# A change to a kernel

A Trainium2 kernel in Tile. Each change is traced through the code before it is run; then its result is given, and at the end why.

## The inputs

From the reference program:

~~~python
D_MODEL = 1024
BATCH = 1
SEQ = 1024
DEPTH = 2
HEAD_DIM = 64
N_HEADS_A = D_MODEL // (2 * HEAD_DIM)
N_HEADS_B = D_MODEL // (2 * HEAD_DIM)
N_HEADS_C = D_MODEL // (2 * HEAD_DIM)
A_WIDTH = N_HEADS_A * HEAD_DIM
B_WIDTH = N_HEADS_B * HEAD_DIM
HYB_IN = 3 * A_WIDTH + 3 * B_WIDTH + N_HEADS_B
DIFF_QK = 2 * N_HEADS_C * HEAD_DIM
DIFF_V = N_HEADS_C * 2 * HEAD_DIM
D_FF = 2816
CONV_WIDTH = 3
ROPE_THETA = 10000.0
DILATED_PATTERNS = ((128, 1), (512, 4), (2048, 16))
BLOCK_Q = 128
NORM_EPS = 1e-6
SUBLN_EPS = 1e-5
N_EVEN = (DEPTH + 1) // 2
N_ODD = DEPTH // 2
kernel_name = "hybrid_dilated_fox_diffattn_convglu"
_drawn_inputs = setup_inputs
def setup_inputs(seed: int = 0) -> dict:
    key = jax.random.key(seed)
    ks = jax.random.split(key, 20)
    nrm = lambda k, shape, fan_in: jax.random.normal(k, shape, jnp.float32) * fan_in ** -0.5
    return {
        "x": jax.random.normal(ks[0], (BATCH, SEQ, D_MODEL), jnp.float32),
        "attn_norm": 1.0 + 0.02 * jax.random.normal(ks[1], (DEPTH, D_MODEL), jnp.float32),
        "ffn_norm": 1.0 + 0.02 * jax.random.normal(ks[2], (DEPTH, D_MODEL), jnp.float32),
        "final_norm": 1.0 + 0.02 * jax.random.normal(ks[3], (D_MODEL,), jnp.float32),
        "hyb_w_in": nrm(ks[4], (N_EVEN, D_MODEL, HYB_IN), D_MODEL),
        "hyb_b_f": 2.0 + 0.5 * jax.random.normal(ks[5], (N_EVEN, N_HEADS_B), jnp.float32),
        "hyb_w_out": nrm(ks[6], (N_EVEN, A_WIDTH + B_WIDTH, D_MODEL), A_WIDTH + B_WIDTH),
        "diff_w_qkv": nrm(ks[7], (N_ODD, D_MODEL, 2 * DIFF_QK + DIFF_V), D_MODEL),
        "diff_lambda": 0.1 * jax.random.normal(ks[8], (N_ODD, 4, HEAD_DIM), jnp.float32),
        "diff_subln": 1.0 + 0.02 * jax.random.normal(ks[9], (N_ODD, 2 * HEAD_DIM), jnp.float32),
        "diff_w_out": nrm(ks[10], (N_ODD, DIFF_V, D_MODEL), DIFF_V),
        "ffn_w_up": nrm(ks[11], (DEPTH, D_MODEL, 2 * D_FF), D_MODEL),
        "ffn_conv_w": nrm(ks[12], (DEPTH, CONV_WIDTH, D_FF), CONV_WIDTH),
        "ffn_conv_b": 0.01 * jax.random.normal(ks[13], (DEPTH, D_FF), jnp.float32),
        "ffn_w_down": nrm(ks[14], (DEPTH, D_FF, D_MODEL), D_FF),
    }
def setup_inputs(seed=0):
    import zlib
    import numpy as np
    out = dict(_drawn_inputs(seed))
    spreads = {}
    factors = {'final_norm': 9.043, 'diff_subln': 13.402, 'ffn_conv_b': 7.332}
    for name, (base, spread) in spreads.items():
        noise = np.random.default_rng([zlib.crc32(name.encode()), seed]).standard_normal(out[name].shape)
        drawn = base * np.exp(spread * noise) if base else spread * noise
        out[name] = __import__('jax').numpy.asarray(drawn.astype(out[name].dtype))
    for name, factor in factors.items():
        out[name] = (out[name] * factor).astype(out[name].dtype)
    return out
~~~

## The kernel

This version passes the check below. Parts that the changes do not touch are left out, as marked.

~~~python
import math
from contextlib import ExitStack
import numpy as np
import concourse.bass as bass
import concourse.tile as tile
from concourse import mybir
from concourse._compat import with_exitstack
F32 = mybir.dt.float32
F32R = mybir.dt.float32r
BF16 = mybir.dt.bfloat16
AF = mybir.ActivationFunctionType
ALU = mybir.AluOpType
AX = mybir.AxisListType
PSUM = bass.MemoryType.PSUM
DRAM = bass.MemoryType.DRAM
P = 128
T = 1024
D = 1024
NK = D // P
HT = 512
NF = 22
DFF = 2816
EPS = 1e-6
SUBEPS = 1e-5
BIG = 3.0e38
NEG = -1.0e30
LAM_INIT = 0.8 - 0.6 * math.exp(-0.3 * 1)
PC = 528
def f(ap):
    return ap.bitcast(F32)
def drain(gen):
# ... lines 32 to 39 stand in the diff
        self.npj = 0
        self.wq, self.wt, self.wnext, self.wstop = [], {}, 0, 1 << 30
    def setup(self):
        nc, tc, a = self.nc, self.tc, self.a
        E = self.ctx.enter_context
        self.cp = E(tc.tile_pool(name="cp", bufs=1))
        self.big = E(tc.tile_pool(name="big", bufs=32))
        self.wp = E(tc.tile_pool(name="wp", bufs=5))
        self.dr = E(tc.tile_pool(name="dr", bufs=1, space=DRAM))
        self.banks = {"A": 2, "B": 1, "O": 1}
        pool = E(tc.tile_pool(name="ps", bufs=1, space=PSUM))
        self.pools = {t: pool for t in self.banks}
        trunk = self
        class Psum:
            @staticmethod
            def tile(shape, dt, name, tag):
                ring = trunk.pmap.get(tag, [tag])
                k = trunk.pcnt.get(tag, 0)
                trunk.pcnt[tag] = k + 1
                bank = ring[k % len(ring)]
                return trunk.pools[bank].tile(shape, dt, name=name, tag=bank, bufs=trunk.banks[bank])
        self.psp = Psum
        self.gn = self.cp.tile([P, 40], F32, name="gn")
        nc.sync.dma_start(self.gn, a["gn"])
        self.ones = self.cp.tile([P, P], F32, name="ones")
        nc.gpsimd.memset(self.ones, 1.0)
    def setup2(self):
        nc, a, cp, ap = self.nc, self.a, self.cp, self.ap
        t1, t2 = (ap.tile([P, T], F32, name="e", tag="e", bufs=self.ebufs)[:, :HT] for _ in range(2))
        self.ident = cp.tile([P, P], F32, name="ident")
        self.put(self.ident, a["ident"])
# ... lines 71 to 73 left out
        self.put(t1[:, :P], a["mqk"])
        nc.vector.tensor_copy(self.mqk, t1[:, :P])
        self.subg = cp.tile([P, 1], F32, name="subg")
        self.put(self.subg, a["subg"])
        lt, lp, ls = t2[:, :256], t2[:, 256:384].rearrange("p (a d) -> p a d", a=2), t2[:, 384:386]
        self.put(lt, a["lam"].broadcast_to([P, 256]))
# ... lines 80 to 85 left out
        nc.vector.tensor_scalar(self.nlam, self.nlam, -LAM_INIT, None, ALU.add)
        nc.vector.tensor_scalar(self.subg, self.subg, 1.0 - LAM_INIT, None, ALU.mult)
    def wadd(self, src, n):
        self.wq.append((src, n))
# ... lines 90 to 92 left out
    def wadd_made(self, make):
        self.wq.append((make, HT))
        return len(self.wq) - 1
    def wget(self, i, ahead=4):
        nc = self.nc
        while self.wnext <= min(i + ahead, len(self.wq) - 1, self.wstop):
# ... lines 99 to 120 left out
    def mm3(self, ps, wh, wl, nh, nl, first, last, **kw):
        mm = self.mm
        mm(ps, wh, nh, start=first, stop=False, **kw)
        mm(ps, wh, nl, start=False, stop=False, **kw)
        mm(ps, wl, nh, start=False, stop=last, **kw)
    def mm3v(self, ps, nh, nl, wh, wl, first, last):
        mm = self.mm
        mm(ps, nh, wh, start=first, stop=False)
        mm(ps, nh, wl, start=False, stop=False)
        mm(ps, nl, wh, start=False, stop=last)
    def split(self, hi, lo, src, scale=None):
        nc = self.nc
        if scale is None:
            nc.scalar.activation(hi, src, AF.Copy)
            nc.vector.tensor_tensor(lo, src, f(hi), ALU.subtract)
        else:
            nc.scalar.activation(hi, src, AF.Copy, scale=scale)
            nc.vector.scalar_tensor_tensor(lo, src, scale, f(hi), ALU.mult, ALU.subtract)
    def rsqrt_cols(self, pool, src, w, scale, eps, out=None):
# ... lines 140 to 143 left out
        if isinstance(eps, float):
            nc.vector.tensor_scalar(x, src, scale, eps, ALU.mult, ALU.add)
        else:
            nc.vector.scalar_tensor_tensor(x, src, scale, eps, ALU.mult, ALU.add)
# ... lines 148 to 151 left out
        nc.vector.tensor_scalar(z, z, -0.5, 1.5, ALU.mult, ALU.add)
# ... lines 153 to 157 left out
    def put(self, dst, src):
        self.nc.sync.dma_start(dst, src)
    def store(self, dst, src):
        self.nc.gpsimd.dma_start(dst, src)
    def cols_to_dram(self, pool, cols, w, row):
# ... lines 163 to 167 left out
        self.put(row.rearrange("o (b q) -> (o b) q", q=P), s[:w])
# ... lines 169 to 180 left out
    def norm_a(self, st, c, half, src, gi):
        nc = self.nc
        if gi is not None:
            g = self.gn[:, gi * 8 + c:gi * 8 + c + 1]
            st["h"][c, half] = self.big.tile([P, HT], F32R, name="nh", tag="big")
# ... lines 186 to 193 left out
    def norm_b(self, st, c, half, src, gi, sq):
        nc = self.nc
        if gi is not None:
            g = self.gn[:, gi * 8 + c:gi * 8 + c + 1]
            st["l"][c, half] = self.big.tile([P, HT], F32R, name="nl", tag="big")
            nc.vector.scalar_tensor_tensor(st["l"][c, half], src, g, f(st["h"][c, half]),
                                           ALU.mult, ALU.subtract)
        if c:
            nc.vector.tensor_tensor(st["acc"][half], st["acc"][half], sq, ALU.add)
    def norm_chunk(self, st, c, half, src, gi):
        self.norm_b(st, c, half, src, gi, self.norm_a(st, c, half, src, gi))
# ... lines 205 to 227 left out
    def g_mm(self, ps, idx, n, half, ks=range(NK)):
        for k in ks:
# ... lines 230 to 232 left out
    def out_heads(self, o, half, k):
        if k not in self.odirect:
            self.split_out(o, half, None, self.od[0][k], self.od[1][k], 0)
            return
        self.O[k, half] = (self.big.tile([P, HT], F32R, name="oh_", tag="big"),
                           self.big.tile([P, HT], F32R, name="ol_", tag="big"))
        self.split(*self.O[k, half], o)
    def split_out(self, o, half, scale, dst_h, dst_l, r):
# ... lines 241 to 243 left out
        self.split(hi, lo, o, scale)
        c = slice(half * HT, (half + 1) * HT)
        self.store(dst_h[r:r + P, c], f(hi))
        self.store(dst_l[r:r + P, c], f(lo))
# ... lines 248 to 255 left out
    def rope_b(self, ab, x2, half, scale, dst, r):
        nc, ap = self.nc, self.ap
        c = slice(half * HT, (half + 1) * HT)
        ts = []
        for tab in (self.tabs[1], self.tabs[0]):
            t = ap.tile([P, HT], F32, name="rt2", tag="rt2", bufs=2)
            nc.vector.tensor_tensor(t, x2, tab[:, c], ALU.mult)
            ts.append(t)
        for d, op in ((0, ALU.subtract), (1, ALU.add)):
            nc.vector.tensor_tensor(ab[d], ab[d], ts[d], op)
# ... lines 266 to 271 left out
    def job_rope(self, s1, s2, n, scale, dst, r):
        w1, w2 = self.wadd8(s1), self.wadd8(s2)
        def gen():
# ... lines 275 to 281 left out
        return Job(gen, 4 * 8 * 0.64)
    def job_plain(self, src, n, scale, dst, r):
        nc = self.nc
        w = self.wadd8(src)
        def gen():
# ... lines 287 to 293 left out
        return Job(gen, 2 * 8 * 0.64)
    def job_v(self, src, n, nh, dv, dst, fg=None):
# ... lines 296 to 298 left out
        def gen():
            for tb in range(8):
                ps = self.pj()
                yield from self.v_mm(ps, n, idx, N, tb)
                self.v_out(ps, n, nh, dv, dst, tb)
                if fg is not None:
                    nc.vector.scalar_tensor_tensor(self.fg[:, tb * 8:tb * 8 + 8], ps[:, 256:264],
                                                   n["rc"][:, tb:tb + 1],
                                                   self.bf[:, tb * 8:tb * 8 + 8], ALU.mult, ALU.add)
            if fg is not None:
                self.forget(self.fg)
        return Job(gen, 8 * 8 * 0.33)
    def v_mm(self, ps, n, idx, N, tb, ks=range(NK)):
        t = slice(tb % 4 * P, (tb % 4 + 1) * P)
        for k in ks:
# ... lines 314 to 318 left out
    def v_out(self, ps, n, nh, dv, dst, tb):
        di, h0 = dst
        v = self.ap.tile([P, HT], F32R, name="so_h", tag="so_h", bufs=self.sbufs).rearrange("p (h d) -> p h d", h=nh)
        self.split(v[:, :, 0:dv], v[:, :, dv:], ps[:, :256].rearrange("p (h d) -> p h d", h=nh),
                   n["rc"][:, tb:tb + 1])
        self.store(self.vd[di][h0:h0 + nh, :, tb, :].rearrange("h p d -> p h d"), f(v))
    def forget(self, z):
        nc, ap = self.nc, self.ap
        t = ap.tile([P, 64], F32, name="fg_t", bufs=1)
        lf = ap.tile([P, 64], F32, name="fg_l", bufs=1)
        nc.vector.tensor_scalar(t, z, -1.0, None, ALU.mult)
        nc.vector.tensor_tensor(t, t, z, ALU.min)
        nc.scalar.activation(t, t, AF.Exp)
        nc.scalar.activation(t, t, AF.Ln, bias=1.0)
        nc.vector.scalar_tensor_tensor(lf, z, 0.0, t, ALU.min, ALU.subtract)
        pre = ap.tile([P, 64], F32, name="fg_p", bufs=1)
        nc.gpsimd.memset(pre[:, 0:8], 0.0)
        for tb in range(1, 8):
            nc.vector.tensor_tensor(pre[:, tb * 8:tb * 8 + 8], pre[:, tb * 8 - 8:tb * 8],
                                    lf[:, tb * 8 - 8:tb * 8], ALU.add)
        ps = self.small()
        self.mm(ps[:, :64], self.tri, lf, start=True, stop=False)
        self.mm(ps[:, :64], self.ones, pre, start=False, stop=True)
        cs = t
        nc.vector.tensor_copy(cs, ps[:, :64])
        pt = self.small()
        self.flipped(pt[:64, :P], cs, self.ident)
        s = ap.tile([64, P], F32, name="fg_s", bufs=1)
        nc.scalar.activation(s, pt[:64, :P], AF.Copy)
        self.cd = self.dr.tile([8, 8, P], F32, name="cd")
        self.put(self.cd.rearrange("a b q -> (a b) q"), s)
    def job_load(self, O, k, after):
        def gen():
            for half in range(2):
                c = slice(half * HT, (half + 1) * HT)
# ... lines 354 to 371 stand in the diff
                        wh, wl = self.wget(idx[m])
                        s = slice(i * P, (i + 1) * P)
# ... lines 374 to 380 stand in the diff
            ev.append((R - at["cl"], 0, i, u.load, 0.0, 0.0))
            for r in range(4):
                ev.append((R + r, 1, i, *u.rows[r]))
                for g, x in enumerate(u.tr[r]):
                    ev.append((R + r + at["ct"] + 0.5 * g, 3, i, *x))
                if r % 2:
                    for g, x in enumerate(u.pv[r // 2]):
                        ev.append((R + r + at["cp"] + 0.5 * g, 4, i, *x))
            R += 4
            e = R - 1 + at["cp"] + 0.5 * (len(u.pv[1]) - 1)
            late = [0.02, 0.04, 0.06] if u.fast else [at["cf1"], at["cf2"], at["cf3"]] if u.fin else []
            for dt, fn in zip(late, u.fin):
                ev.append((e + dt, 5, i, fn, 0.0, 0.3))
            ev.append((e + (late[-1] if late else 0.0), 6, i, lambda: None, 0.0, 0.0))
        return ev
    pinned = (5,)
    def weave(self, ev, jobs, deadline, margin):
        ev.sort(key=lambda e: (e[0], e[1]))
        ftotal = sum(j.cost for j in jobs)
        C, L, c, l, first = [], [], 0.0, 0.0, {}
        for k, e in enumerate(ev):
            if e[1] == 0:
                first[e[2]] = k
            c += e[4]
            l += e[5]
            C.append(c)
            L.append(l)
        pts = [(0, 0.0)]
        for u, nj in sorted(deadline.items()):
            pts.append((first[u - margin], sum(j.cost for j in jobs[:nj])))
        pts.append((len(ev) - 1, ftotal))
# ... lines 412 to 417 left out
        st = {"job": 0, "gen": None, "done": 0.0}
        fins = set()
        lastq = max(k for k, e in enumerate(ev) if e[1] == 1)
        def fill(upto, final=False):
            while st["done"] < upto and st["job"] < len(jobs):
                jb = jobs[st["job"]]
                if st["gen"] is None:
                    if jb.after is not None and jb.after not in fins and not final:
                        return
                    st["gen"] = jb.gen()
                try:
                    st["done"] += next(st["gen"])
                except StopIteration:
                    st["job"] += 1
                    st["gen"] = None
        for k, (tm, kind, i, fn, cost, load) in enumerate(ev):
            if kind == 0 and i in deadline:
                while st["job"] < deadline[i]:
# ... lines 436 to 441 left out
            if kind == 6:
                fins.add(i)
# ... lines 444 to 447 left out
        assert st["job"] == len(jobs), (st["job"], len(jobs))
    def load_k(self, comps):
        ks = self.ap.tile([P, T], F32R, name="KS", tag="KS", bufs=self.kbufs)
        o = 0
        for h, l, r, n in comps:
            for src, b in ((h, 0), (l, 64)):
                self.put(f(ks[b + o:b + o + n]), src[r:r + n, :])
            o += n
        return ks
    def load_q(self, comps, half):
        c = slice(half * HT, (half + 1) * HT)
        qss = []
        for comp in comps:
            both = [self.ap.tile([P, HT], F32R, name=x, tag=x, bufs=self.qbufs) for x in ("QS", "QL")]
            for t, part in zip(both, (0, 1)):
                for b in (0, 64):
                    o = b
                    for x in comp:
                        self.put(f(t[o:o + x[3]]), x[part][x[2]:x[2] + x[3], c])
                        o += x[3]
            qss.append(both)
        return qss
    def scores(self, d, ks, q, i4, k0, w, diag):
        mm = self.mm
        qi = slice(i4 * P, (i4 + 1) * P)
        mm(d[:, :w], q[0][:, qi], ks[:, k0:k0 + w], start=True, stop=False)
        mm(d[:, :w], q[1][:, qi], ks[:, k0:k0 + w], start=False, stop=diag is None)
# ... lines 475 to 477 left out
    def logits(self, ks, q, i4, W, in1, mask, e, out):
        init = BIG
        for k0, w in [(0, 384), (384, 256)] if W == 640 else [(k, min(W - k, HT)) for k in range(0, W, HT)]:
            last = k0 + w == W
            d = self.psp.tile([P, HT], F32, name="D", tag="D")
            self.scores(d, ks, q, i4, k0, w, (w - P, mask) if last and mask is not None else None)
            a = out if last else self.ap.tile([P, 1], F32, name="mn", tag="mn", bufs=4)
            self.nc.vector.tensor_tensor_reduce(out=e[:, k0:k0 + w], in0=d[:, :w], in1=in1(k0, w), scale=1.0,
                                                scalar=init, op0=ALU.add, op1=ALU.min, accum_out=a)
            init = a
    def flip(self, L, half, i4, g):
# ... lines 489 to 491 left out
        def fn():
# ... lines 493 to 502 left out
            self.split(ph[:, :n, r], pl[:, :n, r], t[:, :n * P].rearrange("p (j q) -> p j q", j=n))
        return fn, n * 0.11, 2 * (n * P * 0.00104 + 0.1)
    def values(self, L, V, half, p, g, mms, end):
        nb = 4 * half + 2 * p + 2
        js = range(4 * g, min(4 * g + 4, nb))
        def fn():
            if p == 0 and g == 0:
                L["o"] = self.psp.tile([P, HT], F32, name="O", tag="O")
            ph, pl = L["ph"].pop((p, g))
# ... lines 512 to 518 left out
    def unit(self, L, V, half, load, row, mms, end, npass, fin, fast=False):
# ... lines 520 to 529 left out
    def units_AB(self, h0, qrows, krows):
# ... lines 531 to 533 left out
        def mk(half, m):
            L = {"ph": {}, "e": {}}
            def load():
# ... lines 537 to 542 left out
                if half == 0:
                    v = ap.tile([P, 8, 128], F32R, name="V", tag="V", bufs=3)
                    self.put(f(v), self.vd[0][h0 + m])
                    H["v"].append(v)
                    if not isA:
                        nb = ap.tile([P, T], F32, name="ncb", tag="tab", bufs=2)
                        row = self.cd.rearrange("b h q -> h b q")[h0 + m - 8:h0 + m - 7]
                        self.put(nb.rearrange("p (b q) -> p b q", q=P), row.broadcast_to([P, 8, P]))
                        H["nb"].append(nb)
            def row(i4):
                i = 4 * half + i4
                W = (i + 1) * P
# ... lines 555 to 557 left out
                    st = ap.tile([P, 4], F32, name="st", tag="st", bufs=6)
# ... lines 559 to 571 left out
            def end(o):
# ... lines 573 to 578 left out
                nc.vector.tensor_tensor(o2[64 * m:64 * m + 64], o[:64], t, ALU.add)
# ... lines 580 to 583 left out
    def units_C(self, hd, qC, kC, fast=False):
        nc = self.nc
        H = {}
        def mk(half):
            L = {"ph": {}, "e": {}}
            def load():
# ... lines 590 to 596 left out
                self.put(f(v), self.vd[1][hd, :, 4 * half:4 * half + 4, :])
                H["v"].append(v)
                L["l"] = ap.tile([P, 2, 4], F32, name="ls", tag="ls", bufs=3)
            def row(i4):
                W = (4 * half + i4 + 1) * P
                def fn():
                    ap = self.ap
                    nm = ap.tile([P, 2], F32, name="nm", tag="nm", bufs=6)
                    e = [ap.tile([P, T], F32, name="e", tag="e", bufs=self.ebufs) for _ in range(2)]
# ... lines 606 to 617 left out
                    nc.vector.scalar_tensor_tensor(e[0][:, :W], e[1][:, :W], c[:, 1:2], e[0][:, :W],
                                                   ALU.mult, ALU.add)
# ... lines 620 to 627 left out
                ra = L["ra"] = self.ap.tile([P, HT], F32, name="Ra", tag="Ra", bufs=1)
                nc.scalar.activation(ra, o, AF.Copy)
            fin = [lambda: self.fin_C1(L), lambda: self.fin_C2(hd, half, L, fast),
                   lambda: self.fin_C3(hd, half, L)]
            return self.unit(L, lambda j: H["v"][j // 4][:, j % 4], half, load, row, mms, end, 3, fin, fast)
        return [mk(half) for half in range(2)]
    def fin_C1(self, L):
        nc, l1 = self.nc, L["l"][:, 0]
        pt = self.small()
        pr = self.ap.tile([P, 4], F32, name="pr", tag="pr", bufs=2)
        for tb in range(4):
            s = slice(tb * P, (tb + 1) * P)
            self.flipped(pt[:, s], L["ra"][:, s], self.ident)
        for tb in range(4):
            s = slice(tb * P, (tb + 1) * P)
            nc.scalar.activation(pt[:, s], pt[:, s], AF.Square, accum_out=pr[:, tb:tb + 1])
        ep = self.ap.tile([P, 8], F32, name="ep", tag="ep", bufs=2)[:, :4]
        nc.vector.scalar_tensor_tensor(ep, l1, SUBEPS, l1, ALU.mult, ALU.mult)
        L["r"] = self.rsqrt_cols(self.ap, pr, 4, 1.0 / P, ep)
    def fin_C2(self, hd, half, L, fast):
        ap = self.ap
        if fast:
            ri = self.spread(L["r"], ap, ("rt2", 2))
        else:
            row = self.dr.tile([1, HT], F32, name=f"sr{hd}_{half}")
            self.cols_to_dram(ap, L["r"], 4, row)
            ri = ap.tile([P, HT], F32, name="rt2", tag="rt2", bufs=2)
            self.put(ri, row.broadcast_to([P, HT]))
        L["ri"] = ri
    def fin_C3(self, hd, half, L):
# ... lines 658 to 664 stand in the diff
        src = {"1": a["wgate"], "2": a["wup"]}
        def raw(fc, name):
            if (fc, name) not in R:
                tag, bufs = ("sc", self.nsc) if (fc, name) == (0, "12") else ("wq", self.nwq)
                t = R[fc, name] = self.fp.tile([P, HT], F32, name="wq", tag=tag, bufs=bufs)
                i = int(name[1]) - 1
                self.put(t, src[name[0]][l, fc][:, i * HT:(i + 1) * HT])
            return R[fc, name]
        def sum_(dst, x, y, op):
            nc.gpsimd.tensor_tensor(dst, x, y, op)
            return dst
        def made(fc, p):
            def make():
                if p in (1, 2):
                    return raw(fc, "1%d" % p)
                if p == 6:
                    for x in ("11", "21", "22"):
                        raw(fc, x)
                    y = R[fc, "S1"] = self.fp.tile([P, HT], F32, name="wq", tag="wq", bufs=self.nwq)
                    sum_(y, R[fc, "21"], R[fc, "22"], ALU.add)
                    sum_(R[fc, "21"], R[fc, "11"], R[fc, "21"], ALU.subtract)
                    return sum_(R[fc, "11"], y, R[fc, "11"], ALU.subtract)
                if p == 7:
                    raw(fc, "12")
                    return R[fc, "21"]
                if p == 5:
                    return R[fc, "S1"]
                if p == 3:
                    return sum_(R[fc, "12"], R[fc, "12"], R[fc, "11"], ALU.subtract)
                return R[fc, "22"]
            return make
        order = self.ffn_order()
        for fc, p in order:
            if fc < self.NH and p in (1, 2):
                W[fc, p] = self.wadd(src["1"][l, fc][:, (p - 1) * HT:p * HT], HT)
            else:
                W[fc, p] = self.wadd_made(made(fc, p))
        D = {}
        for q in range(4):
            for k in range(NF):
# ... lines 705 to 719 stand in the diff
                    order.append((fc + 1, -p))
        return order
    def block_mm(self, ps, w, b):
        wh, wl = self.wget(w)
        first, last, b = b
        for k in range(4):
            s = slice(k * P, (k + 1) * P)
            self.mm3(ps, wh[:, s], wl[:, s], *b[k], first and k == 0, last and k == 3, skip_group_check=True)
    def ffn_up(self, l, plan, blocks, down):
        nc, fp = self.nc, self.fp
        cw = fp.tile([P, 4 * NF], F32, name="cw")
        self.put(cw, self.a["cw"][l])
        order, W, _ = plan
        h0, h1 = slice(0, HT), slice(HT, T)
        ps, s, g, v, late = {}, {}, {}, {}, []
        def scratch():
            return fp.tile([P, HT], F32, name="sc", tag="sc", bufs=self.nsc)
        def gate(fc):
            g[fc] = fp.tile([P, T + 2], F32, name="g", tag="g", bufs=self.ng)
# ... lines 739 to 747 stand in the diff
            first, last = p in (1, 6, 5), p in (2, 4, 3)
            if first:
# ... lines 750 to 759 stand in the diff
            elif p == 2:
                gate(fc)
                nc.scalar.activation(g[fc][:, 2:2 + HT], t, AF.Copy)
# ... lines 763 to 772 stand in the diff
                conv(fc)
            else:
                nc.vector.tensor_tensor(s[fc, 0], s[fc, 0], t, ALU.add)
                late.append(fc)
            if p == 7 and fc + 1 < self.NH:
                back(fc + 1)
        def conv(fc):
            gt, c0 = g.pop(fc), fc * 4
            x = v[fc] = fp.tile([P, T], F32, name="v", tag="v", bufs=2)
            nc.scalar.activation(x, gt[:, 0:T], AF.Identity, scale=cw[:, c0:c0 + 1], bias=cw[:, c0 + 3:c0 + 4])
            for j in (1, 2):
                nc.vector.scalar_tensor_tensor(x, gt[:, j:j + T], cw[:, c0 + j:c0 + j + 1], x,
                                               ALU.mult, ALU.add)
            silu = nc.scalar.activation(x, x, AF.Silu)
            if fc == NF - 1:
                with self.tc.issue_after(silu.ins if hasattr(silu, "ins") else silu):
                    nc.scalar.preload_act_table_set("natural_log_exp_and_others")
        def close():
            while late:
                fc = late.pop(0)
                x = v.pop(fc)
                nc.vector.tensor_tensor(x[:, h0], x[:, h0], s.pop((fc, 0)), ALU.mult)
                nc.vector.tensor_tensor(x[:, h1], x[:, h1], s.pop((fc, 3)), ALU.mult)
                self.store(self.act[l][fc], x)
        def run():
            for fc, p in rest:
                todo = bool(late)
# ... lines 800 to 809 stand in the diff
        return lead, run
    def acts(self, l):
        fp, acts = self.fp, []
        def act(i):
            while len(acts) <= min(i + 3, 4 * NF - 1):
                q, k = divmod(len(acts), NF)
                raw = fp.tile([P, HT], F32, name="ar", tag="sc", bufs=self.nsc)
                self.put(raw, self.act[l][k][:, q // 2 * HT:(q // 2 + 1) * HT])
                hi, lo = (fp.tile([P, HT], F32R, name=x, tag="bt", bufs=self.nbt) for x in ("ah", "al"))
                self.split(hi, lo, raw)
                acts.append((hi, lo))
            return acts[i]
        return act
    def ffn_down(self, l, plan, act, h, after, mid):
        nc, fp = self.nc, self.fp
        D = plan[2]
        for q in range(4):
            hf, mh = divmod(q, 2)
            ps = [self.pj(t) for t in (("A", "A", "B", "O"), ("S", "S", "Q", "Q"))[mh]]
            def put(m, c):
                t = 4 * mh + m
                o = slice(c.start - hf * HT, c.stop - hf * HT)
                nc.vector.tensor_tensor(h[t, hf][:, o], h[t, hf][:, o], ps[m][:, o], ALU.add)
                after(t, c)
            self.pmap["small"] = ["A"] if q == 3 else ["Q"]
            end = NF - 3
            for k in range(end):
                b = act(q * NF + k)
                wh, wl = self.wget(D[q, k])
                for m in range(4):
                    s = slice(m * P, (m + 1) * P)
                    self.mm3(ps[m], wh[:, s], wl[:, s], *b, k == 0, False, skip_group_check=True)
                if k == 6:
                    for m in range(4 * mh, 4 * mh + 4):
                        c = slice(hf * HT, (hf + 1) * HT)
                        h[m, hf] = fp.tile([P, HT], F32, name="h", tag="wq", bufs=self.nwq)
                        self.put(h[m, hf], self.parts[l][m][:, c])
                    if q == 2:
                        mid()
            parts = [slice(0, HT)] if q < 3 or l == 0 else [slice(0, 256), slice(256, HT)]
            tail = [(act(q * NF + k), self.wget(D[q, k])) for k in range(end, NF)]
            for c in parts:
                for m in range(4):
                    s = slice(m * P, (m + 1) * P)
                    for i, (b, (wh, wl)) in enumerate(tail):
                        self.mm3(ps[m][:, c], wh[:, s], wl[:, s], b[0][:, c], b[1][:, c], False,
                                 i == 2 and c.stop == HT, skip_group_check=True)
                    put(m, slice(c.start + hf * HT, c.stop + hf * HT))
    def token_blocks(self, st, gi, half, m, src):
        self.nc.vector.scalar_tensor_tensor(src, src, self.gn[:, gi * 8 + m:gi * 8 + m + 1],
                                            st["rb"][:, half * HT:(half + 1) * HT], ALU.mult, ALU.mult)
    def run(self):
        nc, tc, a = self.nc, self.tc, self.a
        self.setup()
        dr = self.dr
        dt = lambda name, rows, k: [dr.tile([rows, T], F32, name=f"{name}{i}") for i in range(k)]
        qA, kA = dt("qA", 256, 4), dt("kA", 256, 4)
        qB, kB = dt("qB", 512, 2), dt("kB", 512, 2)
        qC, kC = dt("qC", 512, 4), dt("kC", 512, 4)
        self.vd = [dr.tile([16, P, 8, 128], F32, name="v0"), dr.tile([8, P, 8, 256], F32, name="v1")]
        ods = [[[dr.tile([P, T], F32, name=f"od{l}{i}_{c}") for c in range(8)] for i in range(2)]
               for l in range(2)]
# ... lines 872 to 878 stand in the diff
        stF = [self.norm_new() for _ in range(2)]
        H = [None, None]
        Os = [{}, {}]
        self.odirect = (6, 7)
        cs = [slice(hf * HT, (hf + 1) * HT) for hf in range(2)]
        def out_jobs(l, w, base):
            st, gi, O = stF[l], 2 * l + 1, Os[l]
            def add(src, norm):
                def b(m, half):
                    t = f(self.big.tile([P, HT], F32R, name="rt", tag="big"))
                    self.store(t, src(m)[:, cs[half]])
                    return t
                def e(m, half, ps, t):
                    nc.vector.tensor_tensor(t, t, ps, ALU.add)
                    self.store(parts[l][m][:, cs[half]], t)
                    if norm:
                        self.norm_chunk(st, m, half, t, None)
                return b, e
            def stats():
                self.norm_cols(st, 0)
                yield 0.4
# ... lines 900 to 913 stand in the diff
            jobs = [self.job_load(O, k, last(k)) for k in range(4)]
# ... lines 915 to 922 stand in the diff
        n = stA[0]
        w = a["wqkA"]
        piece = lambda g, i: self.wadd(w[g][:, i * HT:(i + 1) * HT], HT)
        vpiece = lambda i: self.wadd(a["wvA"][0][:, i * HT:(i + 1) * HT], HT)
        w1a, w2a, v0, v1, w1b, w2b, v2, v3 = (piece(0, 0), piece(1, 0), vpiece(0), vpiece(1),
                                              piece(0, 1), piece(1, 1), vpiece(2), vpiece(3))
        J0 = [self.job_rope(w[2], w[3], n, None, kA, 0),
              self.job_rope(w[4], w[5], n, -0.125, qA, P),
              self.job_rope(w[6], w[7], n, None, kA, P),
              self.job_v(a["wvA"][1], n, 4, 64, (0, 4))]
        for g in range(2):
            w = a["wqkB"]
            J0 += [self.job_v(a["wvB0"], n, 4, 64, (0, 8), True) if g == 0 else
                   self.job_v(a["wvB1"], n, 4, 64, (0, 12))]
            for p in range(2 * g, 2 * g + 2):
                J0 += [self.job_plain(w[2 * p], n, -0.125, qB, p * P),
                       self.job_plain(w[2 * p + 1], n, None, kB, p * P)]
        J0 += out_jobs(0, a["woA"], lambda m: a["xT"][m * P:(m + 1) * P, :])
        O0 = "woA7"
        F0 = self.plan_ffn(0)
        J1 = []
        n = stA[1]
        vC0 = first_v(a["wvC"][0], 256)
        for g in range(4):
            w = a["wqkC"]
            if g:
                J1 += [self.job_v(a["wvC"][g], n, 2, P, (1, 2 * g))]
            J1 += [self.job_rope(w[4 * g], w[4 * g + 1], n, -0.125, qC, g * P),
                   self.job_rope(w[4 * g + 2], w[4 * g + 3], n, None, kC, g * P)]
        J1 += out_jobs(1, a["woC"], lambda m: hs[m])
# ... lines 953 to 961 left out
        self.od, self.O = ods[0], Os[0]
        nc.scalar.preload_act_table_set("natural_log_exp_and_others")
        self.ap = ap = es.enter_context(tc.tile_pool(name="ap0", bufs=2))
        st = n = stA[0]
# ... lines 966 to 970 left out
        for c in range(NK):
# ... lines 972 to 976 left out
            for half in range(2):
                self.norm_chunk(st, c, half, xc[:, cs[half]], 0)
            if c in (1, 3):
                self.wget([v1, w2b][c // 2], 0)
        self.put(C, a["cos"])
        self.put(S, a["sin"])
        self.setup2()
        xq = [self.pj(t) for t in ("A", "A", "B", "O")]
# ... lines 985 to 997 left out
        for half in range(2):
# ... lines 999 to 1002 left out
        for half in range(2):
            self.norm_rows(st, half, ap, ("rt2", 2))
            for t in (C, S):
                nc.vector.tensor_tensor(t[:, cs[half]], t[:, cs[half]], st["rb"][:, cs[half]], ALU.mult)
        self.tabs = (C, S)
        for half in range(2):
# ... lines 1009 to 1017 left out
        drain(J0[0].gen())
        self.Mt = ap.tile([P, T + P], F32, name="Mt", bufs=1)
        self.put(self.Mt, a["mt"])
        self.put(self.tri, a["tri"])
        self.put(self.bf, a["bf"].broadcast_to([P, 64]))
# ... lines 1023 to 1037 left out
        def channel(l, es, w7, F, after, mid):
            st, gi = stF[l], 2 * l + 1
            self.bank_pool(S=2, Q=2)
            self.bank_map(gu=["A", "S"], dn=["Q", "B", "Q"], small=["O"])
            o7 = []
            for i in range(2):
                raw = self.wp.tile([P, PC], F32, name="wr", tag="wr", bufs=self.wraw)[:, :HT]
                nc.sync.dma_start(raw, a[w7][:, i * HT:(i + 1) * HT])
                o7.append([self.big.tile([P, HT], F32R, name="o7", tag="big") for _ in range(2)])
                self.split(*o7[i], raw)
# ... lines 1048 to 1058 left out
            def bt():
                nbt[0] += 1
                return small() if nbt[0] <= 24 else self.big.tile([P, HT], F32R, name="bt", tag="big")
            def cut(p, t):
                B.setdefault(p, []).append((bt(), bt()))
                self.split(*B[p][-1], t)
# ... lines 1065 to 1067 left out
            lead(2)
            x = [wq() for _ in range(8)]
            for m in range(8):
                self.put(x[m], parts[l][m][:, cs[1]])
            for m in range(8):
                ps = self.pj("dn")
                wh, wl = (t[:, m % 4 * P:(m % 4 + 1) * P] for t in o7[m // 4])
                self.mm3(ps, wh, wl, *Os[l][7, 1], True, True)
                nc.vector.tensor_tensor(x[m], x[m], ps, ALU.add)
                self.norm_chunk(st, m, 1, x[m], None)
                self.store(parts[l][m][:, cs[1]], x[m])
            b0 = [wq() for _ in range(4)] + [f(small()) for _ in range(4)]
            for m in (0, 4, 1, 5, 2, 6, 3, 7):
                self.put(b0[m], half0[m])
            lead(2)
            self.norm_cols(st, 1)
            lead(2)
            self.norm_rows(st, 1, fp, ("sc", self.nsc))
            lead(self.nlead - 6)
            T2 = {}
            sub = ALU.subtract
            tt = nc.vector.tensor_tensor
            for k in range(4):
                for m in (k, k + 4):
                    self.token_blocks(st, gi, 1, m, x[m])
                if k % 2 == 0:
                    z = fp.tile([P, T], F32, name="v", tag="v", bufs=2)
                T2[k] = z[:, cs[k % 2]]
                tt(b0[k], x[k], b0[k], sub)
                tt(T2[k], x[k + 4], b0[k], sub)
# ... lines 1098 to 1111 stand in the diff
                cut(3, x[k + 4])
            lead(2)
            for k in range(4):
                cut(4, T2[k])
            run()
            h = H[l] = {}
            self.ffn_down(l, F, act, h, after, mid)
            return es
        st1 = stA[1]
        pend = []
        def flush():
            for m, hf, sq in pend:
                self.norm_b(st1, m, hf, H[0][m, hf], 2, sq)
            del pend[:]
        def after0(m, c):
            hf = c.start // HT
            if (m, hf) == (0, 0):
                st1["acct"] = st1["sqt"] = lambda half=0: self.fp.tile([P, HT], F32, name="sc", tag="sc",
                                                                       bufs=self.nsc)
            sq = self.norm_a(st1, m, hf, H[0][m, hf], 2)
            flush()
            pend.append((m, hf, sq))
            self.store(hs[m][:, cs[hf]], H[0][m, hf])
        def mid0():
            flush()
            self.norm_cols(st1, 0)
            self.norm_rows(st1, 0, self.fp, ("sc", self.nsc))
        es = channel(0, es, O0, F0, after0, mid0)
        flush()
        self.pmap["small"], self.pmap["gu"] = ["S"], ["A", "A", "B", "O"]
        n = stA[1]
        vq = [self.pj("gu") for _ in range(4)]
# ... lines 1144 to 1154 left out
        self.od, self.O = ods[1], Os[1]
# ... lines 1156 to 1162 left out
        self.put(C, a["cos"])
        S = n["rb"]
        for hf in range(2):
            c = cs[hf]
            nc.vector.tensor_tensor(C[:, c], C[:, c], n["rb"][:, c], ALU.mult)
            t = ap.tile([P, HT], F32, name="rt1", tag="rt1", bufs=2)
            self.put(t, a["sin"][:, c])
# ... lines 1170 to 1176 left out
        for j in J1[:2]:
            drain(j.gen())
# ... lines 1179 to 1191 left out
        def after1(m, c):
# ... lines 1193 to 1202 left out
            nc.vector.tensor_tensor(acc[hf][:, o], acc[hf][:, o], sq, ALU.add)
            if m == 7 and hf:
                self.finish(acc[hf][:, o], H[1], c)
        es = channel(1, es, O1, F1, after1, lambda: self.finish(acc[0], H[1], cs[0]))
        es.close()
    def finish(self, acc, h, c):
# ... lines 1209 to 1219 left out
        for m in range(8):
            y = f(self.big.tile([P, HT], F32R, name="y", tag="big"))[:, :n * P]
            nc.vector.scalar_tensor_tensor(y, h[m, c.start // HT][:, c.start % HT:c.start % HT + n * P],
                                           self.gn[:, 32 + m:33 + m], rp, ALU.mult, ALU.mult)
            self.put(self.out[m * P:(m + 1) * P, c], y)
# ... lines 1225 to 1239 left out
def _layout(i):
# ... lines 1241 to 1267 left out
    r["wdown"] = i["ffn_w_down"].reshape(2, NF, P, D)
    cw = np.concatenate([i["ffn_conv_w"], i["ffn_conv_b"][:, None]], axis=1)
    r["cw"] = cw.reshape(2, 4, NF, P).transpose(0, 3, 2, 1).reshape(2, P, 4 * NF)
# ... lines 1271 to 1299 left out
~~~

## The check

Each version is built for the chip and then run in the instruction-level simulator with its race detector on. The run must end, and the outputs must be finite and agree with the reference within bounds. A version can fail by a data race, a semaphore race, a deadlock, NaN or inf, wrong values, a read of memory that it has not written, or a refusal by the build. The simulator fills memory that was never written with NaN and refuses most reads of bytes that still belong to an earlier tile. Tile gives a tile its slot at its first write; tiles of one tag take their slots in the order in which the code first writes them, while other ready work may be reordered; a deadlock over slots is found when the kernel is built. The race detector takes semaphore waits and drains, with what follows from them, as order. Queue order serves between TensorE's matmuls and transposes, except in the row-tile case below; on another engine it does not order a compute instruction's write after an earlier compute instruction's read, whatever the distance. It also counts as data races, when nothing orders them, two engines on one PSUM bank and 32-partition quadrant, reads included; two matmuls from different row tiles of one tiling mode into one bank and quadrant; and two Pool instructions in which different Q7 cores both read or both write the same 16 partitions, the cores being counted from each operand's start partition. A wait on an engine's compute instruction covers its earlier compute instructions. Most reads of SBUF or PSUM bytes last written under another tensor's name are refused, padding included.

## Change 1, to the kernel above

~~~diff
--- before.py
+++ after.py
@@ -32,8 +32,8 @@
     for _ in gen:
         pass
 class Job:
-    def __init__(self, gen, cost, after=None):
-        self.gen, self.cost, self.after = gen, cost, after
+    def __init__(self, gen, cost, after=None, fetch=None):
+        self.gen, self.cost, self.after, self.fetch = gen, cost, after, fetch
 class Trunk:
     def __init__(self, ctx, tc, a, out):
         self.ctx, self.tc, self.nc, self.a, self.out = ctx, tc, tc.nc, a, out
@@ -354,18 +354,19 @@
                 O[k, half] = (self.big.tile([P, HT], F32R, name="oh_", tag="big"),
                               self.big.tile([P, HT], F32R, name="ol_", tag="big"))
                 for i in range(2):
-                    self.put(f(O[k, half][i]), self.od[i][k][:, c])
+                    self.store(f(O[k, half][i]), self.od[i][k][:, c])
             yield 0.0
         return Job(gen, 0.0, after)
     def job_out(self, w, ks, halves, O, base, evict, after, depth=5):
         idx = [self.wadd(w[m][:, ks[0] * P:(ks[-1] + 1) * P], len(ks) * P) for m in range(8)]
+        todo, nxt = [(m, half) for m in range(8) for half in halves], []
+        def fetch():
+            while todo and len(nxt) < depth:
+                nxt.append(base(*todo.pop(0)))
         def gen():
-            todo = [(m, half) for m in range(8) for half in halves]
-            nxt = [base(*todo.pop(0))]
             for m in range(8):
                 for half in halves:
-                    while todo and len(nxt) < depth:
-                        nxt.append(base(*todo.pop(0)))
+                    fetch()
                     t = nxt.pop(0)
                     ps = self.pj()
                     for i, k in enumerate(ks):
@@ -374,7 +375,7 @@
                         self.mm3(ps, wh[:, s], wl[:, s], *O[k, half], k == ks[0], k == ks[-1])
                         yield 0.64
                     evict(m, half, ps, t)
-        return Job(gen, 8 * len(halves) * len(ks) * 0.64, after)
+        return Job(gen, 8 * len(halves) * len(ks) * 0.64, after, fetch)
     def events(self, units, at):
         ev, R = [], 0
         for i, u in enumerate(units):
@@ -658,7 +659,7 @@
         nc, ra, ri = self.nc, L["ra"], L["ri"]
         nc.vector.scalar_tensor_tensor(ra, ra, self.subg, ri, ALU.mult, ALU.mult)
         self.out_heads(ra, half, hd)
-    NH = 9
+    NH = 10
     def plan_ffn(self, l):
         a, nc = self.a, self.nc
         R, W = {}, {}
@@ -705,15 +706,13 @@
                 D[q, k] = self.wadd(a["wdown"][l, k][:, (q % 2) * HT:(q % 2 + 1) * HT], HT)
         return order, W, D
     def ffn_order(self):
-        early = [(f0 + i, p) for f0 in range(0, self.NH - 1, 2) for p in (1, 2) for i in (0, 1)]
-        early += [(self.NH - 1, p) for p in (1, 2)]
-        late = early[-5:]
-        order = early[:-5]
+        early = [(f0 + i, p) for f0 in range(0, self.NH, 2) for p in (1, 2) for i in (0, 1)]
+        order, late = early[:-5], early[-5:]
         self.nlead = len(order)
-        for p in (6, 7, 5, 3, 4):
+        for p in (6, 5, 7, 3, 4):
             order += [(0, p), late.pop(0)]
         for fc in range(1, NF):
-            for p in (6, -1, 7, 5, -2, 3, 4):
+            for p in (6, -1, 5, 7, -2, 3, 4):
                 if p > 0:
                     order.append((fc, p))
                 elif fc + 1 < NF and fc + 1 >= self.NH:
@@ -739,9 +738,9 @@
             nc.vector.memset(g[fc][:, 0:2], 0.0)
         def back(fc):
             s[fc, 0] = scratch()
-            self.put(s[fc, 0], self.early[fc - 1][0])
+            self.put(s[fc, 0], self.early[fc][0])
             gate(fc)
-            self.put(g[fc][:, 2:2 + HT], self.early[fc - 1][1])
+            self.put(g[fc][:, 2:2 + HT], self.early[fc][1])
         def bank(fc, p):
             return ps[fc, {1: "a", 2: "a", 6: "b", 7: "b", 4: "b", 5: "c", 3: "c"}[p]]
         def step(fc, p):
@@ -750,10 +749,10 @@
                 ps[fc, {1: "a", 6: "b", 5: "c"}[p]] = self.pj({1: "A", 6: "S", 5: "Q"}[p])
             t = bank(fc, p)
             self.block_mm(t, W[fc, p], (first, last, blocks[p]))
-            if p in (1, 2) and 0 < fc < self.NH:
+            if p in (1, 2) and fc < self.NH:
                 x = scratch()
                 nc.scalar.activation(x, t, AF.Copy)
-                self.store(self.early[fc - 1][p - 1], x)
+                self.store(self.early[fc][p - 1], x)
             elif p == 1:
                 s[fc, 0] = scratch()
                 nc.scalar.activation(s[fc, 0], t, AF.Copy)
@@ -763,10 +762,10 @@
             elif p == 6:
                 s[fc, 2] = scratch()
                 nc.vector.tensor_tensor(s[fc, 2], s[fc, 0], t, ALU.add)
-            elif p == 7:
+            elif p == 5:
                 s[fc, 3] = scratch()
                 nc.vector.tensor_tensor(s[fc, 3], s[fc, 0], t, ALU.add)
-            elif p == 5:
+            elif p == 7:
                 nc.vector.tensor_tensor(s[fc, 3], s[fc, 3], t, ALU.add)
             elif p == 3:
                 nc.vector.tensor_tensor(g[fc][:, 2 + HT:2 + T], s[fc, 2], t, ALU.add)
@@ -800,10 +799,11 @@
                 step(fc, p)
                 if todo:
                     close()
-                if (fc, p) == (NF - 1, 5):
+                if (fc, p) == (NF - 1, 7):
                     down()
             close()
         rest = list(order)
+        back(0)
         def lead(n):
             for _ in range(n):
                 step(*rest.pop(0))
@@ -872,7 +872,7 @@
         parts = [[dr.tile([P, T], F32, name=f"hp{l}_{m}") for m in range(8)] for l in range(2)]
         hs = [dr.tile([P, T], F32, name=f"hs{m}") for m in range(8)]
         self.parts = parts
-        self.early = [[dr.tile([P, HT], F32, name=f"e{c}_{i}") for i in range(2)] for c in range(self.NH - 1)]
+        self.early = [[dr.tile([P, HT], F32, name=f"e{c}_{i}") for i in range(2)] for c in range(self.NH)]
         half0 = [dr.tile([P, HT], F32, name=f"nt{m}") for m in range(8)]
         self.act = [[dr.tile([P, T], F32, name=f"act{l}_{c}") for c in range(NF)] for l in range(2)]
         stA = [self.norm_new() for _ in range(2)]
@@ -900,14 +900,21 @@
                 self.norm_rows(st, 0, self.ap, ("rt2", 2))
                 yield 0.9
             def blocks():
-                for m in range(8):
-                    t = f(self.big.tile([P, HT], F32R, name="t0", tag="big"))
-                    self.put(t, parts[l][m][:, cs[0]])
-                    self.token_blocks(st, gi, 0, m, t)
-                    self.store(half0[m], t)
-                    st["h"][m, 0], st["l"][m, 0] = (self.big.tile([P, HT], F32R, name=x, tag="big")
-                                                    for x in ("nh", "nl"))
-                    self.split(st["h"][m, 0], st["l"][m, 0], t)
+                ts = []
+                for m in range(10):
+                    if m < 8:
+                        t = f(self.big.tile([P, HT], F32R, name="t0", tag="big"))
+                        self.put(t, parts[l][m][:, cs[0]])
+                        ts.append(t)
+                    if m == 0:
+                        rest.fetch()
+                    if 0 < m < 9:
+                        self.token_blocks(st, gi, 0, m - 1, ts[m - 1])
+                        self.store(half0[m - 1], ts[m - 1])
+                    if m > 1:
+                        hl = (self.big.tile([P, HT], F32R, name=x, tag="big") for x in ("nh", "nl"))
+                        st["h"][m - 2, 0], st["l"][m - 2, 0] = hl
+                        self.split(st["h"][m - 2, 0], st["l"][m - 2, 0], ts[m - 2])
                 yield 0.0
             last = lambda k: 4 * k + 3 if l == 0 else 2 * k + 1
             part = lambda m: parts[l][m]
@@ -915,8 +922,9 @@
             jobs += [self.job_out(w, [0, 1, 2, 3], [0, 1], O, *add(base, False), last(3))]
             jobs += [self.job_load(O, k, last(k)) for k in range(4, 6)]
             jobs += [self.job_out(w, [4, 5, 6, 7], [0], O, *add(part, True), 29 if l == 0 else 13)]
+            rest = self.job_out(w, [4, 5, 6], [1], O, *add(part, False), 27 if l == 0 else 14, 3)
             jobs += [Job(stats, 1.3), Job(blocks, 0.0)]
-            jobs += [self.job_out(w, [4, 5, 6], [1], O, *add(part, False), 27 if l == 0 else 14, 3)]
+            jobs += [rest]
             return jobs
         def first_v(src, N):
             return [self.wadd(src[:, i * 2 * N:(i + 1) * 2 * N], 2 * N) for i in range(4)]
@@ -1098,14 +1106,14 @@
                 cut(6, T2[k])
             lead(2)
             for k in range(4):
-                tt(x[k], x[k + 4], x[k], sub)
-                cut(7, x[k])
+                cut(5, b0[k])
             self.wstop = F[1][1, 6]
             lead(2)
             for k in range(4):
                 tt(T2[k], b0[k + 4], T2[k], sub)
             for k in range(4):
-                cut(5, b0[k])
+                tt(x[k], x[k + 4], x[k], sub)
+                cut(7, x[k])
             self.wstop = 1 << 30
             lead(2)
             for k in range(4):
~~~

### Trace

1. The diff, hunk by hunk.
 - `Job` gains a `fetch` attribute.
 - `job_load` moves its reads of `self.od` from the sync queue (`put`) to the gpsimd queue (`store`). Destinations are `big` slots.
 - `job_out` lifts `todo` and `nxt` out of `gen` and offers `fetch`; the Job carries it.
 - `NH` goes from 9 to 10.
 - `ffn_order` builds pairs up to NH and runs 6, 5, 7, 3, 4 in place of 6, 7, 5, 3, 4.
 - `back` indexes `self.early[fc]` instead of `self.early[fc - 1]`.
 - `step` stores the p = 1, 2 results of fc = 0 to `early` too.
 - `step` exchanges which of products 5 and 7 creates `s[fc, 3]`.
 - `run` triggers `down()` at (21, 7); `back(0)` is added in the body of `ffn_up`.
 - `self.early` gets NH pairs of DRAM tiles.
 - `blocks` is staged over ten trips and calls `rest.fetch()`; `rest` is created ahead of the stats and blocks jobs.
 - In `channel`, cut 5 comes before cut 7.

2. `job_load` on gpsimd. Source `self.od[i][k][:, c]` is F32 DRAM and `f(O[k, half][i])` is an F32 view, so no cast takes place. Could the read overtake the stores in `split_out`? Both touch a DRAM tile, and Tile orders the read after the write by semaphore. The Trainium skill's DMA page says that two DMAs on one queue are not ordered by the queue, so that wait is what counts, and tile tracking supplies it. Closed.

3. `fetch`. For a depth 5 job with 16 pairs, the old code popped one and then filled to 5; the new first `fetch()` fills `nxt` to 5. The same tiles are made in the same order. For `rest`, depth 3 and halves [1], `blocks` makes three `rt` tiles at m = 0; the later `gen` finds `len(nxt)` equal to 3 and goes on by one per trip. The source is `parts[l][m][:, cs[1]]` for m = 0, 1, 2, written by `evict` in the first `job_out` (halves [0, 1]), an earlier job in the list. The `rest` closure variable is bound before any generator runs. Its `wadd` calls still follow those of the [4, 5, 6, 7] job, since stats and blocks add no weights. Closed.

4. Slots of `big` (32) in `blocks`. Visible live tiles: `O[4..7, 1]` take 8, prefetched `rt` 3, `nh` and `nl` up to 16.
 - At m = 2, t0, t1 and t2 exist and one pair is made: 8 + 3 + 3 + 2 = 16.
 - At m = 7, t5 to t7 and six pairs: 8 + 3 + 3 + 12 = 26.
 - At m = 9, t7 and eight pairs: 8 + 3 + 1 + 16 = 28.
 The accumulators' pool is in lines left out, but four slots of headroom remain on the printed tiles. The index arithmetic covers chunks 0 to 7 for load, multiply (m - 1) and split (m - 2). `half0` is stored after the multiply and the split only reads. No fault shown.

5. `ffn_order`. `early` has 5 × 4 = 20 entries. The first 15 go to `order`, ending in (6,2) preceded by (7,1); the last five are (7,2), (8,1), (9,1), (8,2), (9,2). `nlead` is 15. `channel` takes 2 + 2 + 2 + (15 - 6) = 15. The next pairs are (0,6),(7,2); (0,5),(8,1); (0,7),(9,1); (0,3),(8,2); then `run` starts with (0,4),(9,2). Before these, the cuts supply blocks 6, 5, 7, 3, 4 in that order. The counts agree.

6. PSUM accumulation with 5 ahead of 7. Bank b starts at 6, goes on at 7 and ends at 4; bank c starts at 5 and ends at 3. Both orders hold. Old `s[fc,3]` was s0 + (M6 + M7) + M5; new is s0 + M5, then + (M6 + M7) from bank b. The sum is the same. `g` second half is s2 + (M5 + M3), unchanged. The b and c banks come from separate tags S and Q, so no start flag clears the other's bits.

7. Weights. `made` for 6 writes S1; 5 returns S1; 7 loads "12" and returns "21"; 3 uses "12" and "11". With 5 before 7, "12" is still loaded before 3. Closed.

8. Cuts. `cut(5, b0[k])` reads `b0[0..3]`, which neither the T2 nor the x subtraction alters. Cut 7 still follows `tt(x[k], x[k + 4], x[k], sub)`. The T2 update, which ends the use of `b0[k + 4]`, still sits before the third group of eight `bt` tiles, so the ring is demanded in the same pattern as before. Closed.

9. `self.early` size and indices. NH = 10 pairs, fc 0 to 9, and `back(fc + 1)` under `p == 7 and fc + 1 < self.NH` reaches 9 at most. (9,2) is stored right after (0,4), while `back(9)` comes at (8,7). `back(1)` comes at (0,7), after (1,2) in the leading 15. So for fc ≥ 1 every read follows its write.

10. `back(0)`. Who writes `e0_0` and `e0_1` before it? The line stands after `rest = list(order)` at the indentation of the body of `ffn_up`; the preceding `close()` ends `run`. So it executes while `ffn_up` is being called, before `return lead, run`. Its body is `self.put(s[fc, 0], self.early[fc][0])` and `self.put(g[fc][:, 2:2 + HT], self.early[fc][1])`.
 The only printed writer is `self.store(self.early[fc][p - 1], x)` in `step`. `step` is a local function reached only through `lead` and `run`, both called after `ffn_up` has returned. `rest` still holds (0,1) and (0,2) at that moment.

11. Can the tracker reverse this? The reads of `e0_0` and `e0_1` are traced before the stores of (0,1) and (0,2), so the later stores become write-after-read and must wait for the reads. Reordering of ready work cannot put them first. In the call for l = 0 the two DRAM tiles have no earlier writer under their names: `early` is made once in `run`, as fresh tiles of `dr`. Both `put` reads therefore take bytes that were never written. This closes on the failure.

12. Aftermath, were the read allowed. The NaN fill would go into `s[0,0]` and `g[0]`, then through `s[0,2] = s[0,0] + t` into outputs. In layer 1, the same line would bring back layer 0's values. Both are later than the unwritten read itself.

13. Weighing. The queue move, the prefetch, the new order of 5 and 7, the cuts and the slot counts hold on the printed lines. `back(0)` fails on every schedule, because program order puts the read ahead of the only writer. NaN in the outputs would be its consequence, so the first failure expected is the read of never-written DRAM in `e0_0` or `e0_1`.

Verdict before the run: it reads memory that it has not written, or goes out of bounds (chance of passing: 3 in 100).

### Result

The version produced NaN or inf.

~~~text
NonfiniteError: e0_0_151 has 65536 nan elements, 100%
~~~

## Trying a fix

Steps 10 and 11 found this. The message's `e0_0` is `self.early[0][0]`, and its 65536 NaN elements are 128 × 512, the whole tile: `back(0)` reads it while (0,1) is still in `rest`. The recall must follow (0,2) and precede (0,6).

~~~diff
--- before.py
+++ after.py
@@ -748,4 +748,6 @@
             if first:
                 ps[fc, {1: "a", 6: "b", 5: "c"}[p]] = self.pj({1: "A", 6: "S", 5: "Q"}[p])
+            if (fc, p) == (0, 6):
+                back(0)
             t = bank(fc, p)
             self.block_mm(t, W[fc, p], (first, last, blocks[p]))
@@ -804,5 +806,4 @@
             close()
         rest = list(order)
-        back(0)
         def lead(n):
             for _ in range(n):
~~~

Both stores of chunk 0 lie among the fifteen leading steps, so the read at (0,6) is traced after them and waits for them. `s[0, 0]` and `g[0]` now exist before product 6 first uses them, in both layers. They take their `sc` and `g` slots later than in the version that was built, and before `back(1)`. What remains is a changed slot order in `sc`, whose size is not printed, or a hidden fault behind the NaN. Chance of passing: 85 in 100.

The patched version passed the check.

The pass confirms the recall's new place in both layers of the simulated run; the patched version was not run on a chip. The fault is cured: the stores are traced first, and the whole change stays, the recall included. A recall traced right after the (0,2) store would also follow both stores; whether its slots would fit there was not tried. Two wordings need correction. Product 6 uses only `s[0, 0]`; `g[0]` is first used by product 3. The bound is the read of `s[fc, 0]` inside (0,6), after its matmuls, not the start of that step.

## Why change 1 failed

Tile takes the order of a read and a write of the same bytes of one DRAM tile from the order in which the code traces them: a store traced after a read of those bytes waits for that read. The rule comes from Tile's dependency tracking, and the check's NaN fill shows the break.

Before the change, chunk 0 never went through `early`: `step` wrote `s[0, 0]` and `g[0]` on chip at (0,1) and (0,2).

A chip would be harmed too (not run): layer 0 would read whatever DRAM held.

The trace in hindsight. Steps 10 and 11 decided it, and the pass after the recall was moved bears them out. The verdict named a read of unwritten memory; the check reported that read through its NaN fill, as a nonfinite tile, and not as a refused access.

Recounted: 20 early entries split 15 and 5, `lead` takes 2 + 2 + 2 + 9 = 15, and the `big` sums are 16, 26 and 28.

Step 4 leaves the accumulators' pool to lines left out, and step 8's "third group of eight `bt` tiles" rests on `small()` and on lines beside `cut` that are not printed. The patched version keeps the queue move, the prefetch and the order of 5 and 7, so its pass settles those doubts for the simulator only, and for these hunks together.

To carry over. When a value is written to a tile and read back, in DRAM or on chip, check that the read is traced after the writes that it needs. A call in the body of a function that otherwise defines closures runs before any closure that is called only after it returns.
